# A change to a kernel

A Trainium2 kernel in Tile. Each change is traced through the code before it is run; then its result is given, and at the end why.

## The inputs

From the reference program:

~~~python
D_MODEL = 1024
BATCH = 1
SEQ = 256
DEPTH = 2
N_MIXERS = 2
N_HEADS = 16
HEAD_DIM = D_MODEL // N_HEADS
MOBA_BLOCK = 256
MOBA_TOPK = 3
Q_CHUNK = 32
ROPE_THETA = 10000.0
CONV_WIDTH = 3
D_FF = 2816
RMS_EPS = 1e-6
NEG_INF = -1e30
N_CONV_LAYERS = (DEPTH + 1) // 2
N_ATTN_LAYERS = DEPTH // 2
kernel_name = "hybrid_shortconv_moba_convffn"
_drawn_inputs = setup_inputs
def setup_inputs(seed: int = 0) -> dict:
    key = jax.random.key(seed)
    ks = jax.random.split(key, 16)
    D = D_MODEL
    f32 = jnp.float32
    def nrm(k, shape, scale):
        return jax.random.normal(k, shape, dtype=f32) * scale
    return {
        "x": nrm(ks[0], (BATCH, SEQ, D), 1.0),
        "mix_norm": 1.0 + nrm(ks[1], (DEPTH, D), 0.02),
        "sc_w_in": nrm(ks[2], (N_CONV_LAYERS, D, 3 * D), D ** -0.5),
        "sc_w_conv": nrm(ks[3], (N_CONV_LAYERS, CONV_WIDTH, D), CONV_WIDTH ** -0.5),
        "sc_w_out": nrm(ks[4], (N_CONV_LAYERS, D, D), D ** -0.5),
        "moba_w_qkv": nrm(ks[5], (N_ATTN_LAYERS, D, 3 * D), D ** -0.5),
        "moba_w_o": nrm(ks[6], (N_ATTN_LAYERS, D, D), D ** -0.5),
        "ffn_norm": 1.0 + nrm(ks[7], (DEPTH, D), 0.02),
        "ffn_w_up": nrm(ks[8], (DEPTH, D, 2 * D_FF), D ** -0.5),
        "ffn_w_conv": nrm(ks[9], (DEPTH, CONV_WIDTH, 2 * D_FF), CONV_WIDTH ** -0.5),
        "ffn_w_down": nrm(ks[10], (DEPTH, D_FF, D), D_FF ** -0.5),
        "final_norm": 1.0 + nrm(ks[11], (D,), 0.02),
    }
def setup_inputs(seed=0):
    import zlib
    import numpy as np
    out = dict(_drawn_inputs(seed))
    spreads = {}
    factors = {'ffn_norm': 3.469, 'final_norm': 2.827}
    for name, (base, spread) in spreads.items():
        noise = np.random.default_rng([zlib.crc32(name.encode()), seed]).standard_normal(out[name].shape)
        drawn = base * np.exp(spread * noise) if base else spread * noise
        out[name] = __import__('jax').numpy.asarray(drawn.astype(out[name].dtype))
    for name, factor in factors.items():
        out[name] = (out[name] * factor).astype(out[name].dtype)
    return out
~~~

## The kernel

This version passes the check below.

~~~python
from contextlib import ExitStack
import numpy as np
import concourse.bass as bass
import concourse.tile as tile
from concourse import mybir
from concourse._compat import with_exitstack
F32 = mybir.dt.float32
F32R = mybir.dt.float32r
AF = mybir.ActivationFunctionType
ALU = mybir.AluOpType
P = 128
D = 1024
T = 256
DFF = 2816
NH = 16
HD = 64
ND = D // P
NF = DFF // P
EPS = 1e-6
NEG = -1e30
U = 1024
U0 = 3 * 2 * P
LAG_MIX = 2
LAG_FFN = 4
NG = 5
LOADS = 5
SPLITS = 5
AHEAD = 3
NBIG = 10
NT = 10
NPS = 7
def weight_plan():
    plan = [("first", q) for q in range(4)]
    for j in range(ND):
        if j:
            plan += [("in", 0, 1, j), ("in", 0, 2, j), ("in", 0, 0, j)]
        if j >= LAG_MIX:
            plan.append(("out", 0, j - LAG_MIX))
    plan += [("out", 0, j) for j in range(ND - LAG_MIX, ND)]
    for layer in range(2):
        if layer == 1:
            plan += [("v", h, c) for h in range(2) for c in range(4)]
            for p in range(ND):
                plan += [("q", p), ("k", p)]
            plan += [("o", p) for p in range(ND)]
        for j in range(NF):
            plan += [("up", layer, 0, j), ("up", layer, 1, j)]
            if j >= LAG_FFN:
                plan.append(("down", layer, j - LAG_FFN))
        plan += [("down", layer, j) for j in range(NF - LAG_FFN, NF)]
    return plan
PLAN = weight_plan()
INDEX = {k: i for i, k in enumerate(PLAN)}
NU = len(PLAN)
WIDTH = [U0 if k[0] == "first" else U for k in PLAN]
CHUNKS = [[0], [1], [2], [3], [4]]
while CHUNKS[-1][-1] + 1 < NU:
    _s = CHUNKS[-1][-1] + 1
    CHUNKS.append(list(range(_s, min(_s + 2, NU))))
CHUNK_OF = {u: (c, sum(WIDTH[v] for v in us if v < u)) for c, us in enumerate(CHUNKS) for u in us}
CHUNK_WIDTH = [sum(WIDTH[u] for u in us) for us in CHUNKS]
CHUNK_START = [P * sum(CHUNK_WIDTH[:c]) for c in range(len(CHUNKS))]
class InOrder:
    def __init__(self, tc, engine):
        self.tc, self.engine, self.last = tc, engine, None
    def __getattr__(self, name):
        f = getattr(self.engine, name)
        def call(*args, **kw):
            r = f(*args, **kw)
            if self.last is not None:
                self.tc.add_manual_dep(
                    r.ins,
                    self.last.name,
                    mybir.DependencyInfo(
                        mybir.DependencyClass.NoSync, mybir.DependencyReason.DATA
                    ),
                    reason="issue order",
                )
            self.last = r.ins
            return r
        return call
@with_exitstack
def trunk(ctx: ExitStack, tc: tile.TileContext, x, wall, gains, small, ropes, masks, out):
    nc = tc.nc
    V, S, G, E = (InOrder(tc, e) for e in (nc.vector, nc.scalar, nc.gpsimd, nc.tensor))
    cp = ctx.enter_context(tc.tile_pool(name="cp", bufs=1))
    wp = ctx.enter_context(tc.tile_pool(name="wp", bufs=LOADS))
    ap_ = ctx.enter_context(tc.tile_pool(name="act", bufs=2))
    pp = ctx.enter_context(tc.tile_pool(name="pp", bufs=4, space=bass.MemoryType.PSUM))
    xt = [cp.tile([P, 2, T], F32, name=f"xt{i}") for i in range(4)]
    gn_c = cp.tile([P, NG * ND], F32, name="gn_c")
    sm = cp.tile([P, 3 * ND + 2 * 3 * 2 * NF], F32, name="sm")
    rope_c = cp.tile([P, 4, T], F32, name="rope_c")
    mk = cp.tile([P, P + T + 2], F32, name="mk")
    ones = cp.tile([P, P], F32, name="ones")
    def gain(i, m):
        return gn_c[:, i * ND + m : i * ND + m + 1]
    def mix_tap(t, j):
        o = t * ND + j
        return sm[:, o : o + 1]
    def ffn_tap(layer, t, half, j):
        o = 3 * ND + ((layer * 3 + t) * 2 + half) * NF + j
        return sm[:, o : o + 1]
    state = {"dma": 0, "split": 0}
    raw, hi, lo = {}, {}, {}
    def load_chunk():
        c = state["dma"]
        state["dma"] += 1
        w = CHUNK_WIDTH[c]
        raw[c] = wp.tile([P, w], F32, name=f"raw{c}", tag="raw", bufs=LOADS)
        s = CHUNK_START[c]
        nc.sync.dma_start(raw[c], wall[s : s + P * w].rearrange("(p f) -> p f", p=P))
    def split_next():
        u = state["split"]
        if u >= NU:
            return
        state["split"] += 1
        c, o = CHUNK_OF[u]
        while state["dma"] <= min(c + LOADS - 1, len(CHUNKS) - 1):
            load_chunk()
        w = WIDTH[u]
        src = raw[c][:, o : o + w]
        hi[u] = wp.tile([P, w], F32R, name=f"hi{u}", tag="hi", bufs=SPLITS)
        lo[u] = wp.tile([P, w], F32R, name=f"lo{u}", tag="lo", bufs=SPLITS)
        S.activation(hi[u], src, AF.Copy)
        V.tensor_sub(lo[u], src, hi[u].bitcast(F32))
    def unit(key):
        u = INDEX[key]
        while state["split"] <= u:
            split_next()
        return hi[u], lo[u]
    tasks = []
    def spawn(*gens):
        tasks.extend(gens)
    def slot(splits=1):
        for _ in range(splits):
            split_next()
        for g in list(tasks):
            if next(g, StopIteration) is StopIteration:
                tasks.remove(g)
    def bank(name, tag="b"):
        return pp.tile([P, 2, T], F32, name=name, tag=tag, bufs=4)
    class Norm:
        def __init__(self):
            self.xh, self.xl, self.acc = [None] * ND, [None] * ND, None
    def xslice(m):
        return xt[m // 2][:, m % 2, :]
    def square(i, pair, nm):
        sq = ap_.tile([P, 2, T], F32, name=f"sq{i}_{pair}", tag="big", bufs=NBIG)
        S.activation(sq, xt[pair], AF.Square)
        if pair == 0:
            nm.acc = sq
        else:
            acc = ap_.tile([P, 2, T], F32, name=f"acc{i}_{pair}", tag="big", bufs=NBIG)
            G.tensor_add(acc, nm.acc, sq)
            nm.acc = acc
    def scaled(i, pair, nm):
        for m in (2 * pair, 2 * pair + 1):
            xh = ap_.tile([P, T], F32R, name=f"xh{i}_{m}", tag=f"xh{m}", bufs=1)
            xl = ap_.tile([P, T], F32R, name=f"xl{i}_{m}", tag=f"xl{m}", bufs=1)
            S.activation(xh, xslice(m), AF.Copy, scale=gain(i, m))
            V.scalar_tensor_tensor(
                xl, xslice(m), gain(i, m), xh.bitcast(F32), op0=ALU.mult, op1=ALU.subtract
            )
            nm.xh[m], nm.xl[m] = xh, xl
    def prep(i, pair, nm):
        scaled(i, pair, nm)
        square(i, pair, nm)
    def sqrt_table():
        t = ap_.tile([P, 1], F32, name="warm", tag="warm", bufs=1)
        S.activation(t, ones[:, 0:1], AF.Sqrt)
    def finish_norm(i, nm, squared=False, cols=False):
        ps = bank(f"ss{i}")
        for h in range(2):
            E.matmul(ps[:, 0, :], ones, nm.acc[:, h, :], start=h == 0, stop=h == 1)
        if cols:
            for t in range(2):
                for h in range(2):
                    E.matmul(
                        ps[:, 1, t : t + 1],
                        nm.acc[:, h, t * P : (t + 1) * P],
                        ones[:, 0:1],
                        start=False,
                        stop=h == 1,
                        skip_group_check=True,
                    )
        n = T + 2 if cols else T
        rms = ap_.tile([P, T + 2], F32, name=f"rms{i}", tag="rms", bufs=1)
        ss = ps.rearrange("p a t -> p (a t)")[:, :n]
        mean = ap_.tile([P, T + 2], F32, name=f"mean{i}", tag="mean", bufs=1)
        V.tensor_scalar(mean[:, :n], ss, 1.0 / D, EPS, op0=ALU.mult, op1=ALU.add)
        S.activation(rms[:, :n], mean[:, :n], AF.Sqrt)
        nm.r = ap_.tile([P, T + 2], F32, name=f"rstd{i}", tag="rstd", bufs=2)
        V.reciprocal(nm.r[:, :n], rms[:, :n])
        if squared:
            nm.r2 = ap_.tile([P, T], F32, name=f"rstd2{i}", tag="rstd2", bufs=1)
            V.tensor_mul(nm.r2, nm.r[:, :T], nm.r[:, :T])
    def passes(dst, w, a, start, stop):
        wh, wl = w
        ah, al = a
        kw = {"skip_group_check": True}
        E.matmul(dst, wh, ah, start=start, stop=False, **kw)
        E.matmul(dst, wh, al, start=False, stop=False, **kw)
        E.matmul(dst, wl, ah, start=False, stop=stop, **kw)
    def project(dst, w, nm, ks=range(ND), start=True):
        wh, wl = w
        for k in ks:
            s = slice(k * P, (k + 1) * P)
            passes(
                dst, (wh[:, s], wl[:, s]), (nm.xh[k], nm.xl[k]), start=start and k == 0, stop=k == ND - 1
            )
    class Accum:
        def __init__(self, name):
            self.b = [bank(f"{name}{i}", tag="a") for i in range(4)]
        def add(self, key, a, first, last, ms=range(ND)):
            wh, wl = unit(key)
            for m in ms:
                s = slice(m * P, (m + 1) * P)
                passes(
                    self.b[m // 2][:, m % 2, :],
                    (wh[:, s], wl[:, s]),
                    a,
                    start=first and m % 2 == 0,
                    stop=last,
                )
        def finish(self, keys, parts, then):
            for pair in range(4):
                for m in (2 * pair, 2 * pair + 1):
                    for n, (key, a) in enumerate(zip(keys, parts)):
                        self.add(key, a, False, n == len(keys) - 1, [m])
                V.tensor_add(xt[pair], xt[pair], self.b[pair])
                then(pair)
                if pair % 2:
                    slot()
    def split_act(h, l, v):
        S.activation(h, v, AF.Copy)
        V.tensor_sub(l, v, h.bitcast(F32))
    def half_tile(name):
        return ap_.tile([P, T], F32, name=name, tag="t", bufs=NT)
    def pair_tile(name):
        return ap_.tile([P, 2, T], F32, name=name, tag="big", bufs=NBIG)
    def split_tiles(name):
        return tuple(
            ap_.tile([P, T], F32R, name=name + c, tag="ps" + c, bufs=NPS) for c in "hl"
        )
    def taps(y, src, w):
        S.activation(y, src, AF.Copy, scale=w(2))
        V.scalar_tensor_tensor(y[:, 1:], src[:, : T - 1], w(1), y[:, 1:], op0=ALU.mult, op1=ALU.add)
        V.scalar_tensor_tensor(y[:, 2:], src[:, : T - 2], w(0), y[:, 2:], op0=ALU.mult, op1=ALU.add)
    nc.scalar.dma_start(gn_c, gains)
    for i in range(4):
        nc.scalar.dma_start(xt[i], x[:, 2 * i : 2 * i + 2, :])
        load_chunk()
    nc.gpsimd.dma_start(sm, small)
    nc.gpsimd.dma_start(rope_c, ropes)
    nc.gpsimd.dma_start(mk, masks)
    ident = mk[:, 0:P]
    causal1 = mk[:, P : P + T]
    causal0 = causal1[:, P:T]
    hmask = [mk[:, P + T + h : P + T + h + 1] for h in range(2)]
    V.memset(ones, 1.0)
    sqrt_table()
    nm = Norm()
    acc, ys = Accum("mo"), {}
    def mix_cv(j, cv_ps, out_y):
        cn, cv, y = (half_tile(f"{n}{j}") for n in ("cn", "cv", "y"))
        V.tensor_mul(cn, cv_ps[:, 0, :], nm0.r2)
        yield
        V.tensor_mul(cv, cv_ps[:, 1, :], cn)
        yield
        taps(y, cv, lambda t: mix_tap(t, j))
        G.tensor_mul(y, y, nm0.r[:, :T])
        out_y.append(y)
    def mix_b(j, b_ps, in_y):
        yield
        yb = half_tile(f"yb{j}")
        V.tensor_mul(yb, b_ps[:, 0, :], in_y[0])
        yield
        ys[j] = split_tiles(f"ys{j}")
        split_act(*ys[j], yb)
    nm0 = nm
    cv_ps, b_ps = bank("cv0"), bank("b0")
    dsts = (cv_ps[:, 0, :], cv_ps[:, 1, :], b_ps[:, 0, :])
    for q in range(4):
        scaled(0, q, nm)
        wh, wl = unit(("first", q))
        for k2 in range(2):
            for i, dst in enumerate(dsts):
                s = slice((2 * i + k2) * P, (2 * i + k2 + 1) * P)
                k = 2 * q + k2
                passes(
                    dst, (wh[:, s], wl[:, s]), (nm.xh[k], nm.xl[k]), start=k == 0 and i != 1, stop=k == 7
                )
    for q in range(4):
        split_next()
        square(0, q, nm)
    finish_norm(0, nm, squared=True)
    box = []
    spawn(mix_cv(0, cv_ps, box))
    slot()
    spawn(mix_b(0, b_ps, box))
    for j in range(1, ND):
        cv_ps, b_ps, box = bank(f"cv{j}"), bank(f"b{j}"), []
        project(cv_ps[:, 0, :], unit(("in", 0, 1, j)), nm)
        spawn(mix_cv(j, cv_ps, box))
        slot()
        project(cv_ps[:, 1, :], unit(("in", 0, 2, j)), nm, start=False)
        slot()
        project(b_ps[:, 0, :], unit(("in", 0, 0, j)), nm)
        spawn(mix_b(j, b_ps, box))
        slot()
        if j >= LAG_MIX:
            acc.add(("out", 0, j - LAG_MIX), ys[j - LAG_MIX], j == LAG_MIX, False)
            slot()
    while tasks:
        slot(0)
    nm = Norm()
    acc.finish(
        [("out", 0, j) for j in (ND - 2, ND - 1)],
        [ys[j] for j in (ND - 2, ND - 1)],
        lambda pair: prep(1, pair, nm),
    )
    def ffn(layer, nm, i, then):
        acc, ps = Accum(f"fo{layer}"), {}
        gus = {}
        def half(j, h, gn, y):
            V.tensor_mul(gn[:, h, :], gus[j][:, h, :], nm.r[:, :T])
            yield
            taps(y[:, h, :], gn[:, h, :], lambda t: ffn_tap(layer, t, h, j))
        def whole(j):
            gn, y = pair_tile(f"gn{layer}_{j}"), pair_tile(f"gy{layer}_{j}")
            s, p = half_tile(f"s{layer}_{j}"), half_tile(f"p{layer}_{j}")
            a = half(j, 0, gn, y)
            next(a)
            yield
            next(a, None)
            b = half(j, 1, gn, y)
            next(b)
            yield
            S.activation(s, y[:, 0, :], AF.Silu)
            next(b, None)
            yield
            V.tensor_mul(p, s, y[:, 1, :])
            yield
            ps[j] = split_tiles(f"ps{layer}_{j}")
            split_act(*ps[j], p)
        for j in range(NF):
            gu = gus[j] = bank(f"gu{layer}_{j}")
            wg, wu = unit(("up", layer, 0, j)), unit(("up", layer, 1, j))
            if j == 0:
                for ks in ((0, 1), (2, 3), (4, 5), (6, 7)):
                    project(gu[:, 0, :], wg, nm, ks)
                    project(gu[:, 1, :], wu, nm, ks, start=False)
                slot()
                finish_norm(i, nm)
                spawn(whole(j))
                slot()
            else:
                project(gu[:, 0, :], wg, nm)
                spawn(whole(j))
                slot()
                project(gu[:, 1, :], wu, nm, start=False)
                slot()
            if j >= LAG_FFN:
                acc.add(("down", layer, j - LAG_FFN), ps[j - LAG_FFN], j == LAG_FFN, False)
                slot()
        for j in range(NF - LAG_FFN, NF - 2):
            acc.add(("down", layer, j), ps[j], False, False)
            slot()
        while tasks:
            slot(0)
        sqrt_table()
        acc.finish(
            [("down", layer, j) for j in (NF - 2, NF - 1)],
            [ps[j] for j in (NF - 2, NF - 1)],
            then,
        )
    nm2 = Norm()
    ffn(0, nm, 1, lambda pair: prep(2, pair, nm2))
    nm = nm2
    vz = [cp.tile([P, NH, P], F32, name=f"vz{t}") for t in range(2)]
    rope = cp.tile([P, 4, T], F32, name="rope")
    for t in range(2):
        G.memset(vz[t], 0.0)
    def evac_v(half, vps):
        for t in range(2):
            src = vps[t].rearrange("p a t -> p (a t)").rearrange("p (h d) -> p h d", d=HD)
            for e in range(2):
                S.activation(
                    vz[t][:, half * 8 + e : half * 8 + 8 : 2, e * HD : (e + 1) * HD],
                    src[:, e::2, :],
                    AF.Copy,
                    scale=nm.r[:, T + t : T + t + 1],
                )
            yield
    def scale_rope():
        for i in range(4):
            G.tensor_mul(rope[:, i, :], rope_c[:, i, :], nm.r[:, :T])
            yield
    for half in range(2):
        vps = [bank(f"v{half}_{t}") for t in range(2)]
        for c in range(4):
            wh, wl = unit(("v", half, c))
            for k2 in range(2):
                k = 2 * c + k2
                s = slice(k2 * 512, (k2 + 1) * 512)
                for t in range(2):
                    ts_ = slice(t * P, (t + 1) * P)
                    dst = vps[t].rearrange("p a t -> p (a t)")
                    kw = {"skip_group_check": True}
                    E.matmul(dst, nm.xh[k][:, ts_], wh[:, s], start=k == 0, stop=False, **kw)
                    E.matmul(dst, nm.xl[k][:, ts_], wh[:, s], start=False, stop=False, **kw)
                    E.matmul(dst, nm.xh[k][:, ts_], wl[:, s], start=False, stop=k == 7, **kw)
            if half == 0 and c == 3:
                finish_norm(2, nm, cols=True)
                spawn(scale_rope())
            if c == 3:
                spawn(evac_v(half, vps))
            slot()
    def rotate(dst, ps, ci, tag):
        rot, t1 = half_tile(f"rot{tag}"), half_tile(f"t1{tag}")
        S.activation(rot[0:64, :], ps[64:128, :], AF.Copy)
        S.activation(rot[64:128, :], ps[0:64, :], AF.Copy)
        V.tensor_mul(t1, ps, rope[:, ci, :])
        G.tensor_mul(rot, rot, rope[:, ci + 1, :])
        yield
        V.tensor_add(dst, t1, rot)
    os_, qs, kzs, prs = {}, {}, {}, {}
    def q_task(p, ps):
        qs[p] = half_tile(f"q{p}")
        yield from rotate(qs[p], ps[:, 0, :], 0, f"q{p}")
    def k_task(p, ps):
        k = half_tile(f"k{p}")
        yield from rotate(k, ps[:, 1, :], 2, f"k{p}")
        kz = kzs[p] = pair_tile(f"kz{p}")
        for h in range(2):
            S.activation(kz[:, h, :], k, AF.Copy, scale=hmask[h])
    def scores(p):
        q, kz = qs.pop(p), kzs.pop(p)
        s0 = bank(f"s0_{p}", tag="a" if p < ND - 1 else "b")
        s1 = bank(f"s1_{p}", tag="a" if p < ND - 1 else "b")
        E.matmul(s0[:, :, :P], q[:, 0:P], kz[:, :, :P], start=True, stop=True)
        E.matmul(s1, q[:, P:T], kz, start=True, stop=True)
        spawn(softmax(p, s0, s1))
    def softmax(p, s0, s1):
        sm0, sm1 = pair_tile(f"sm0_{p}"), pair_tile(f"sm1_{p}")
        mx, nmx, sums, inv = (
            ap_.tile([P, 4], F32, name=f"{n}{p}", tag=n) for n in ("mx", "nmx", "sums", "inv")
        )
        parts = [
            (2 * h + t, src[:, h, :n], dst[:, h, :n], msk)
            for h in range(2)
            for t, (src, dst, msk, n) in enumerate(((s0, sm0, causal0, P), (s1, sm1, causal1, T)))
        ]
        for c, src, dst, msk in parts:
            V.tensor_tensor_reduce(
                dst, src, msk, op0=ALU.add, op1=ALU.max, scale=1.0, scalar=-3.0e38,
                accum_out=mx[:, c : c + 1],
            )
        V.tensor_scalar(nmx, mx, -1.0, None, op0=ALU.mult)
        yield
        for c, _, dst, _ in parts:
            S.activation(dst, dst, AF.Exp, bias=nmx[:, c : c + 1], accum_out=sums[:, c : c + 1])
        yield
        V.reciprocal(inv, sums)
        for c, _, dst, _ in parts:
            V.tensor_scalar(dst, dst, inv[:, c : c + 1], None, op0=ALU.mult)
        prs[p] = (sm0, sm1)
    def attend(p):
        sm0, sm1 = prs.pop(p)
        pts = []
        for h in range(2):
            pt = bank(f"pt{p}_{h}", tag="a" if p < ND - 2 else "b").rearrange("p a t -> p (a t)")
            E.transpose(pt[:, 0:P], sm0[:, h, 0:P], ident)
            E.transpose(pt[:, P:T], sm1[:, h, 0:P], ident)
            E.transpose(pt[:, T : T + P], sm1[:, h, P:T], ident)
            sb = pair_tile(f"ptsb{p}_{h}").rearrange("p a t -> p (a t)")[:, : T + P]
            if h == 0:
                S.activation(sb, pt[:, : T + P], AF.Copy)
            else:
                V.tensor_copy(sb, pt[:, : T + P])
            pts.append(sb)
        return pts
    def values(p, pts):
        o = bank(f"o{p}")
        kw = {"skip_group_check": True}
        for h in range(2):
            v0, v1 = vz[0][:, 2 * p + h, :], vz[1][:, 2 * p + h, :]
            E.matmul(o[:, 0, :], v0, pts[h][:, 0:T], start=h == 0, stop=False, **kw)
            E.matmul(o[:, 0, P:T], v1, pts[h][:, T : T + P], start=False, stop=h == 1, **kw)
        os_[p] = tuple(
            ap_.tile([P, T], F32R, name=f"o{c}{p}", tag=f"o{c}{p}", bufs=1) for c in "hl"
        )
        split_act(*os_[p], o[:, 0, :])
    pts = {}
    def ready(queue):
        return [min(queue)] if queue else []
    for p in range(ND):
        ps = bank(f"qk{p}")
        project(ps[:, 0, :], unit(("q", p)), nm)
        spawn(q_task(p, ps))
        slot()
        for i in ready(kzs):
            scores(i)
        for i in ready(pts):
            values(i, pts.pop(i))
        project(ps[:, 1, :], unit(("k", p)), nm, start=False)
        spawn(k_task(p, ps))
        slot()
        for i in ready(prs):
            pts[i] = attend(i)
    slot(0)
    for i in ready(kzs):
        scores(i)
    acc = Accum("ao")
    for p in range(ND - 2):
        for i in ready(pts):
            values(i, pts.pop(i))
        for i in ready(prs):
            pts[i] = attend(i)
        acc.add(("o", p), os_[p], p == 0, False)
        slot()
    while len(os_) < ND:
        slot(0)
        for i in ready(prs):
            pts[i] = attend(i)
        for i in ready(pts):
            values(i, pts.pop(i))
    nm = Norm()
    acc.finish(
        [("o", p) for p in (ND - 2, ND - 1)],
        [os_[p] for p in (ND - 2, ND - 1)],
        lambda pair: prep(3, pair, nm),
    )
    nmf = Norm()
    ffn(1, nm, 3, lambda pair: square(4, pair, nmf))
    finish_norm(4, nmf)
    for pair in range(4):
        o = pair_tile(f"of{pair}")
        for m in (2 * pair, 2 * pair + 1):
            V.scalar_tensor_tensor(
                o[:, m % 2, :], xslice(m), gain(4, m), nmf.r[:, :T], op0=ALU.mult, op1=ALU.mult
            )
        (nc.sync if pair % 2 else nc.scalar).dma_start(out[:, 2 * pair : 2 * pair + 2, :], o)
def shape_constants():
    half = HD // 2
    inv = np.float32(10000.0) ** (-np.arange(half, dtype=np.float32) / np.float32(half))
    ang = np.arange(T, dtype=np.float32)[:, None] * inv.astype(np.float32)[None, :]
    cos, sin = np.cos(ang).T, np.sin(ang).T
    c4 = np.concatenate([cos] * 4, 0)
    s4 = np.concatenate([-sin, -sin, sin, sin], 0)
    scale = np.float32(HD**-0.5)
    ropes = np.stack([c4 * scale, s4 * scale, c4, s4], 1).astype(np.float32)
    masks = np.zeros((P, P + T + 2), np.float32)
    masks[:, :P] = np.eye(P)
    row, col = np.arange(P)[:, None], np.arange(P)[None, :]
    masks[:, 2 * P : 3 * P] = np.where(col <= row, 0.0, NEG)
    for h in range(2):
        masks[:, P + T + h] = (np.arange(P) // 32) % 2 == h
    return ropes, masks
def kernel(**inputs):
    import concourse.bacc as bacc
    from concourse.bass_utils import run_bass_kernel_spmd
    a = {k: np.asarray(v) for k, v in inputs.items()}
    def columns(w, c):
        return w[:, c].reshape(ND, P, len(c)).transpose(1, 0, 2)
    def head_columns(base, p):
        h = base + 2 * p * HD + np.arange(2 * HD).reshape(2, 2, HD // 2)
        return h.transpose(1, 0, 2).reshape(-1)
    def weight(key):
        kind = key[0]
        if kind == "first":
            w = a["sc_w_in"][0].reshape(4, 2, P, 3, ND, P)[key[1], :, :, :, 0, :]
            return w[:, :, [1, 2, 0]].transpose(1, 2, 0, 3)
        if kind == "in":
            return columns(a["sc_w_in"][0], key[2] * D + key[3] * P + np.arange(P))
        if kind == "out":
            return a["sc_w_out"][0][key[2] * P : (key[2] + 1) * P]
        if kind == "up":
            return columns(a["ffn_w_up"][key[1]], key[2] * DFF + key[3] * P + np.arange(P))
        if kind == "down":
            return a["ffn_w_down"][key[1]][key[2] * P : (key[2] + 1) * P]
        if kind == "v":
            w = a["moba_w_qkv"][0][:, 2 * D + key[1] * 512 : 2 * D + (key[1] + 1) * 512]
            return w.reshape(ND, P, 512)[2 * key[2] : 2 * key[2] + 2].transpose(1, 0, 2)
        if kind in "qk":
            return columns(a["moba_w_qkv"][0], head_columns(D * "qk".index(kind), key[1]))
        return a["moba_w_o"][0][key[1] * P : (key[1] + 1) * P]
    units = [np.ascontiguousarray(weight(k)).reshape(P, -1) for k in PLAN]
    wall = np.concatenate(
        [np.concatenate([units[u] for u in us], 1).reshape(-1) for us in CHUNKS]
    )
    gains = np.stack(
        [a["mix_norm"][0], a["ffn_norm"][0], a["mix_norm"][1], a["ffn_norm"][1], a["final_norm"]]
    )
    small = np.concatenate(
        [a["sc_w_conv"][0].reshape(3 * ND, P), a["ffn_w_conv"].reshape(2 * 3 * 2 * NF, P)]
    ).T
    ropes, masks = shape_constants()
    arrays = {
        "x": a["x"][0].T.reshape(ND, P, T).transpose(1, 0, 2),
        "wall": wall,
        "gains": gains.reshape(NG * ND, P).T,
        "small": small,
        "ropes": ropes,
        "masks": masks,
    }
    arrays = {k: np.ascontiguousarray(v) for k, v in arrays.items()}
    nc = bacc.Bacc("TRN2", target_bir_lowering=False, num_devices=1)
    args = [
        nc.dram_tensor(n, v.shape, mybir.dt.from_np(v.dtype), kind="ExternalInput").ap()
        for n, v in arrays.items()
    ]
    args.append(nc.dram_tensor("out", (P, ND, T), F32, kind="ExternalOutput").ap())
    with tile.TileContext(nc) as tc:
        trunk(tc, *args)
    r = run_bass_kernel_spmd(nc, [arrays], core_ids=[0])
    got = np.asarray(r.results[0]["out"])
    return np.ascontiguousarray(got.transpose(2, 1, 0).reshape(1, T, D))
~~~

## The check

Each version is built for the chip and then run in the instruction-level simulator with its race detector on. The run must end, and the outputs must be finite and agree with the reference within bounds. A version can fail by a data race, a semaphore race, a deadlock, NaN or inf, wrong values, a read of memory that it has not written, or a refusal by the build. The simulator fills memory that was never written with NaN and refuses most reads of bytes that still belong to an earlier tile. Tile gives a tile its slot at its first write; tiles of one tag take their slots in the order in which the code first writes them, while other ready work may be reordered; a deadlock over slots is found when the kernel is built. The race detector takes semaphore waits and drains, with what follows from them, as order. Queue order serves between TensorE's matmuls and transposes, except in the row-tile case below; on another engine it does not order a compute instruction's write after an earlier compute instruction's read, whatever the distance. It also counts as data races, when nothing orders them, two engines on one PSUM bank and 32-partition quadrant, reads included; two matmuls from different row tiles of one tiling mode into one bank and quadrant; and two Pool instructions in which different Q7 cores both read or both write the same 16 partitions, the cores being counted from each operand's start partition. A wait on an engine's compute instruction covers its earlier compute instructions. Most reads of SBUF or PSUM bytes last written under another tensor's name are refused, padding included.

## Change 1, to the kernel above

~~~diff
--- before.py
+++ after.py
@@ -26,7 +26,7 @@
 LOADS = 5
 SPLITS = 5
 AHEAD = 3
-NBIG = 10
+NBIG = 14
 NT = 10
 NPS = 7
 def weight_plan():
@@ -265,7 +265,6 @@
     def mix_cv(j, cv_ps, out_y):
         cn, cv, y = (half_tile(f"{n}{j}") for n in ("cn", "cv", "y"))
         V.tensor_mul(cn, cv_ps[:, 0, :], nm0.r2)
-        yield
         V.tensor_mul(cv, cv_ps[:, 1, :], cn)
         yield
         taps(y, cv, lambda t: mix_tap(t, j))
@@ -302,9 +301,9 @@
     for j in range(1, ND):
         cv_ps, b_ps, box = bank(f"cv{j}"), bank(f"b{j}"), []
         project(cv_ps[:, 0, :], unit(("in", 0, 1, j)), nm)
-        spawn(mix_cv(j, cv_ps, box))
         slot()
         project(cv_ps[:, 1, :], unit(("in", 0, 2, j)), nm, start=False)
+        spawn(mix_cv(j, cv_ps, box))
         slot()
         project(b_ps[:, 0, :], unit(("in", 0, 0, j)), nm)
         spawn(mix_b(j, b_ps, box))
@@ -323,23 +322,15 @@
     def ffn(layer, nm, i, then):
         acc, ps = Accum(f"fo{layer}"), {}
         gus = {}
-        def half(j, h, gn, y):
-            V.tensor_mul(gn[:, h, :], gus[j][:, h, :], nm.r[:, :T])
-            yield
-            taps(y[:, h, :], gn[:, h, :], lambda t: ffn_tap(layer, t, h, j))
         def whole(j):
             gn, y = pair_tile(f"gn{layer}_{j}"), pair_tile(f"gy{layer}_{j}")
             s, p = half_tile(f"s{layer}_{j}"), half_tile(f"p{layer}_{j}")
-            a = half(j, 0, gn, y)
-            next(a)
+            V.tensor_mul(gn, gus[j], nm.r[:, None, :T].to_broadcast([P, 2, T]))
             yield
-            next(a, None)
-            b = half(j, 1, gn, y)
-            next(b)
+            for h in range(2):
+                taps(y[:, h, :], gn[:, h, :], lambda t: ffn_tap(layer, t, h, j))
             yield
             S.activation(s, y[:, 0, :], AF.Silu)
-            next(b, None)
-            yield
             V.tensor_mul(p, s, y[:, 1, :])
             yield
             ps[j] = split_tiles(f"ps{layer}_{j}")
@@ -357,9 +348,9 @@
                 slot()
             else:
                 project(gu[:, 0, :], wg, nm)
-                spawn(whole(j))
                 slot()
                 project(gu[:, 1, :], wu, nm, start=False)
+                spawn(whole(j))
                 slot()
             if j >= LAG_FFN:
                 acc.add(("down", layer, j - LAG_FFN), ps[j - LAG_FFN], j == LAG_FFN, False)
@@ -417,28 +408,22 @@
             if c == 3:
                 spawn(evac_v(half, vps))
             slot()
-    def rotate(dst, ps, ci, tag):
-        rot, t1 = half_tile(f"rot{tag}"), half_tile(f"t1{tag}")
-        S.activation(rot[0:64, :], ps[64:128, :], AF.Copy)
-        S.activation(rot[64:128, :], ps[0:64, :], AF.Copy)
-        V.tensor_mul(t1, ps, rope[:, ci, :])
-        G.tensor_mul(rot, rot, rope[:, ci + 1, :])
+    os_, qs, prs, pts = {}, {}, {}, {}
+    def rotate(p, ps):
+        rot, t1, qk, kz = (pair_tile(f"{n}{p}") for n in ("rot", "t1", "qk", "kz"))
+        S.activation(rot[0:64], ps[64:128], AF.Copy)
+        S.activation(rot[64:128], ps[0:64], AF.Copy)
+        V.tensor_mul(t1, ps, rope[:, 0:2, :])
+        G.tensor_mul(rot, rot, rope[:, 2:4, :])
         yield
-        V.tensor_add(dst, t1, rot)
-    os_, qs, kzs, prs = {}, {}, {}, {}
-    def q_task(p, ps):
-        qs[p] = half_tile(f"q{p}")
-        yield from rotate(qs[p], ps[:, 0, :], 0, f"q{p}")
-    def k_task(p, ps):
-        k = half_tile(f"k{p}")
-        yield from rotate(k, ps[:, 1, :], 2, f"k{p}")
-        kz = kzs[p] = pair_tile(f"kz{p}")
+        V.tensor_add(qk, t1, rot)
         for h in range(2):
-            S.activation(kz[:, h, :], k, AF.Copy, scale=hmask[h])
+            S.activation(kz[:, h, :], qk[:, 1, :], AF.Copy, scale=hmask[h])
+        qs[p] = (qk[:, 0, :], kz)
     def scores(p):
-        q, kz = qs.pop(p), kzs.pop(p)
-        s0 = bank(f"s0_{p}", tag="a" if p < ND - 1 else "b")
-        s1 = bank(f"s1_{p}", tag="a" if p < ND - 1 else "b")
+        q, kz = qs.pop(p)
+        s0 = bank(f"s0_{p}", tag="a" if p < ND - 2 else "b")
+        s1 = bank(f"s1_{p}", tag="a" if p < ND - 2 else "b")
         E.matmul(s0[:, :, :P], q[:, 0:P], kz[:, :, :P], start=True, stop=True)
         E.matmul(s1, q[:, P:T], kz, start=True, stop=True)
         spawn(softmax(p, s0, s1))
@@ -492,40 +477,31 @@
             ap_.tile([P, T], F32R, name=f"o{c}{p}", tag=f"o{c}{p}", bufs=1) for c in "hl"
         )
         split_act(*os_[p], o[:, 0, :])
-    pts = {}
-    def ready(queue):
-        return [min(queue)] if queue else []
+    def attention():
+        if qs:
+            scores(min(qs))
+        if pts:
+            i = min(pts)
+            values(i, pts.pop(i))
+        if prs:
+            i = min(prs)
+            pts[i] = attend(i)
     for p in range(ND):
-        ps = bank(f"qk{p}")
-        project(ps[:, 0, :], unit(("q", p)), nm)
-        spawn(q_task(p, ps))
+        qk_ps = bank(f"qk{p}")
+        project(qk_ps[:, 0, :], unit(("q", p)), nm)
         slot()
-        for i in ready(kzs):
-            scores(i)
-        for i in ready(pts):
-            values(i, pts.pop(i))
-        project(ps[:, 1, :], unit(("k", p)), nm, start=False)
-        spawn(k_task(p, ps))
+        project(qk_ps[:, 1, :], unit(("k", p)), nm, start=False)
+        spawn(rotate(p, qk_ps))
         slot()
-        for i in ready(prs):
-            pts[i] = attend(i)
-    slot(0)
-    for i in ready(kzs):
-        scores(i)
+        attention()
     acc = Accum("ao")
     for p in range(ND - 2):
-        for i in ready(pts):
-            values(i, pts.pop(i))
-        for i in ready(prs):
-            pts[i] = attend(i)
         acc.add(("o", p), os_[p], p == 0, False)
         slot()
+        attention()
     while len(os_) < ND:
         slot(0)
-        for i in ready(prs):
-            pts[i] = attend(i)
-        for i in ready(pts):
-            values(i, pts.pop(i))
+        attention()
     nm = Norm()
     acc.finish(
         [("o", p) for p in (ND - 2, ND - 1)],
@@ -550,7 +526,7 @@
     c4 = np.concatenate([cos] * 4, 0)
     s4 = np.concatenate([-sin, -sin, sin, sin], 0)
     scale = np.float32(HD**-0.5)
-    ropes = np.stack([c4 * scale, s4 * scale, c4, s4], 1).astype(np.float32)
+    ropes = np.stack([c4 * scale, c4, s4 * scale, s4], 1).astype(np.float32)
     masks = np.zeros((P, P + T + 2), np.float32)
     masks[:, :P] = np.eye(P)
     row, col = np.arange(P)[:, None], np.arange(P)[None, :]
~~~

### Trace

1. The hunks, in order.
- `NBIG` goes from 10 to 14: SBUF tag "big", 2 KiB a slot.
- `mix_cv` loses a yield and is spawned after the second projection: tags "t" and "b".
- `ffn` replaces `half` by one broadcast multiply over a [128, 2, 256] bank, and spawns `whole(j)` after the second projection.
- `rotate(p, ps)` handles q and k together, in four "big" tiles. `scores` takes tag "a" only for p < 6.
- `attention()` runs scores, values and attend in that order. In the output-projection loop it now follows `acc.add` and `slot()`.
- `ropes` is reordered to scaled cos, cos, scaled sin, sin.

2. Does SBUF still hold everything? Bytes per partition, with small tiles padded to 32:
- cp: 8192 + 160 + 1152 + 4096 + 1568 + 512 + 16384 + 4096 = 36160.
- wp: raw 5 × 8192 = 40960, hi 20480, lo 20480, in all 81920.
- act: big 14 × 2048 = 28672; xh and xl 16384; t 10240; psh and psl 14336; o tiles 16384; rms, mean and two rstd 4224; rstd2 1024; warm 32; the four softmax tags 256. In all 91552.
- The total is 209632. "SBUF — State Buffer" in the Trainium skill gives about 208 KiB usable, so about 3200 bytes remain.

3. Does `mix_b` read `in_y[0]` before `mix_cv` appends it? For j ≥ 1, slot 2 of the iteration runs both multiplies and slot 3 runs the taps and `out_y.append(y)`, while `mix_b` only reaches its first yield. The read comes one slot later. For j = 0, the append happens in j = 1's first slot, where `mix_b` is again at its first yield. For j = 7, `while tasks` drains the rest. The order holds.

4. Is `V.tensor_mul(gn, gus[j], nm.r[:, None, :T].to_broadcast([P, 2, T]))` legal? It has one PSUM input, one SBUF input with step 0 in the middle dimension, and an SBUF output. Partitions come from dim 0, and every operand starts at partition 0. Both halves of the bank are written before the spawn. For j = 0, `finish_norm` precedes the spawn, so `nm.r` is written. The `taps` lambda captures `h` but is called inside the same loop trip.

5. Is `ps[j - LAG_FFN]` ready? `whole(0)` needs four advances: one at j = 0, two at j = 1, and the fourth at j = 2, so `ps[0]` exists well before j = 4. Later tasks get at least two advances per iteration, and `ps[20]`, `ps[21]` are completed by the drain. Each task holds gn and y for at most about one iteration, within 14 slots.

6. Does the rope reordering match? `rope[:, 0:2, :]` is scaled cos for q and plain cos for k, and `rope[:, 2:4, :]` is scaled sin and plain sin. The bank holds q in half 0 and k in half 1. `scale_rope` multiplies all four by rstd, and its four advances finish in the v section. The cross-half copies start at partitions 0 and 64 and touch one bank. The values agree.

7. The attention schedule by hand. `rotate(p)` is spawned before slot 2 of iteration p, so it advances once there and sets `qs[p]` in slot 1 of p+1. `attention()` at the end of p+1 runs `scores(p)` and spawns `softmax(p)`. Its three advances are slot 1 of p+2 (max), slot 2 of p+2 (exp), and slot 1 of p+3 (`prs[p]`). `attend(p)` then runs at the end of p+3, and `values(p)` at the end of p+4.
- End of p = 1: scores(0).
- End of p = 3: scores(2), attend(0).
- End of p = 4: scores(3), values(0), attend(1).
- End of p = 7: scores(6), values(3), attend(4).
After the loop, `os_` holds 0 to 3, `pts` holds 4, softmax(5) has made two advances, softmax(6) is new, and rotate(7) has made one.

8. Is `os_[p]` present for each add? The trip for p = 0 uses `os_[0]`. Its `attention()` gives `os_[4]`; the next gives `os_[5]`, before the adds of 4 and 5. No key is missing.

9. Which PSUM slots does that trip use? `Accum("ao")` names four banks of tag "a", and `acc.add(("o", 0), os_[0], True, False)` goes over m = 0..7, first writing `b[0]` to `b[3]`. Tag "a" has `bufs=4`, so all four slots are taken once earlier score and transpose banks are released. These accumulators stay in use until `V.tensor_add(xt[pair], xt[pair], self.b[pair])` in `finish`.
The following `slot()` sets `prs[5]` and `qs[7]`. `attention()` calls scores(7), whose tag is "b" as 7 ≥ 6; values(4), tag "b"; and then attend(5). The line there is unchanged: `bank(f"pt{p}_{h}", tag="a" if p < ND - 2 else "b")`. With p = 5 < 6 the tag is "a".

10. Could pt5_0 get a slot before the accumulators? Tiles of one tag are first written in code order, and `ao0..ao3` come first. `E` is also an `InOrder` wrapper, so the transposes into pt5_0 follow the adds in TensorE order. Could an accumulator be released first? Its last access is the `V.tensor_add` of `finish`, which depends on matmuls of `("o", 6)` and `("o", 7)`, issued on `E` after the pt5_0 transposes. Those transposes need a slot of tag "a", and its release needs instructions behind them. The cycle is closed.

11. Was this so before the change? The old `scores(p)` ran in the middle of p+1, so `prs[5]` existed by the end of p = 7 and `attend(5)` ran before the first `acc.add`. The threshold in `attend` fitted that schedule. The new schedule is half an iteration later; the threshold of `scores` moved to `ND - 2` while that of `attend` did not.

12. The tag "b" at the tail: the tiles qk, s, pt and o are each consumed by engine copies or softmax steps, and no accumulator lives there. No earlier fault appears in the projections or either FFN.

13. Weighing: space fits by about 3200 bytes, and the readiness and value checks closed. The fifth bank of tag "a", asked for by `attend(5)` while four accumulators are open, is certain on every schedule and should be found when slots are assigned at build. The remaining doubt is whether the broadcast operand is refused earlier. The forecast is a slot deadlock.

Verdict before the run: it deadlocks (chance of passing: 3 in 100).

### Result

The version deadlocked.

~~~text
DeadlockException: Deadlock detected!
Tile raw72_4850 (needed by I-4851, InstDMACopy from kernel.py::112) is waiting for a slot of tag 'raw' of pool 'wp' (bufs=5); all of that tag's slots are held by raw67_4259, raw68_4374, raw69_4489, raw70_4604, raw71_4747.
Tile pt5_0_4711 (needed by I-4712, InstMatmult from kernel.py::69) is waiting for a slot of tag 'a' of pool 'pp' (bufs=4); all of that tag's slots are held by ao0_4647, ao1_4648, ao2_4649, ao3_4650.
If the tiles on a line above must be live at the same time, raise bufs= for their tag or give some of them another tag.
  line 591, in kernel: with tile.TileContext(nc) as tc:
~~~

## Trying a fix

Steps 9 to 11 found it: pt5_0_4711 waits for tag 'a' while ao0_4647 to ao3_4650 hold its four slots. The raw72_4850 line likely follows from the same stall. The transposes of `attend(5)` need tag "b"; only that threshold was left on the old schedule.

~~~diff
--- before.py
+++ after.py
@@ -456,5 +456,5 @@
         pts = []
         for h in range(2):
-            pt = bank(f"pt{p}_{h}", tag="a" if p < ND - 2 else "b").rearrange("p a t -> p (a t)")
+            pt = bank(f"pt{p}_{h}", tag="a" if p < ND - 3 else "b").rearrange("p a t -> p (a t)")
             E.transpose(pt[:, 0:P], sm0[:, h, 0:P], ident)
             E.transpose(pt[:, P:T], sm1[:, h, 0:P], ident)
~~~

`attend(4)` is the last before the accumulators open and keeps tag "a"; 5, 6 and 7 now take "b". In trip 0, "b" serves s0_7, s1_7, o4, pt5_0 and pt5_1: five tiles for four slots, but o4 is drained by `split_act` before pt5_1 is written. PSUM and SBUF totals stay unchanged. Tag "big" holds about 12 of 14 there. A race or value fault hidden by the build stop remains possible, yet none shows in the code. Chance of passing: 90 in 100.

The patched version passed the check.

The run confirms that tag "b" carries attend(5) to attend(7) without a deadlock; nothing was run on a chip. The patch cures the fault and gives up nothing of the change. Only the transposes of attend(5) move to "b", which they now share with scores and values; attend(6) and attend(7) took "b" under the old threshold too. Another place to mend is likely the loop, with a `slot(0)` and an `attention()` before the first add. "about 12 of 14" recounts to at most 10 in code order in trip 0.

## Why change 1 failed

The rule comes from the message and the code: a tile that needs a slot of a full tag must not be first written before the instructions which release that tag, when `InOrder` puts those behind it. In the passing kernel before the change, attend(5) ran at the end of p = 7, ahead of the first add, so the same threshold was safe.

On a chip. The build stops while the instructions are being ordered, so no program exists and nothing reaches a chip.

The trace in hindsight. The forecast was right, and steps 7, 9 and 10 decided it. Step 5 is false in "`ps[20]`, `ps[21]` are completed by the drain": `ps[20]` is set by the second slot of j = 21 and `ps[21]` by the slot after the add of j = 19, both before `while tasks`. Its "Later tasks get at least two advances per iteration" is also too strong: tasks 1 to 3 are spawned before the second slot of an iteration that has no third, so they get one advance in their own iteration and two or more in later ones. `ps` is still ready in time. Step 11's "half an iteration later" holds for scores; attend moves a whole one, from the end of p+2 to the end of p+3. The space sum recounts to 209632 bytes, about 3200 spare. The broadcast operand, left open in step 13, stands in the patched version, which passed.

To carry over. When a change delays a pipelined stage, recompute the last index whose tile is first written before long-lived accumulators of the same tag open, and check every tag threshold against it, unchanged lines included.
